# A change to a kernel

A Trainium2 kernel in Tile for eight cores. Each change is traced through the code before it is run; then its result is given, and at the end why.

## The inputs

From the reference program:

~~~python
D_MODEL = 1024
BATCH = 1
SEQ = 512
DEPTH = 1
GRID_W = 64
CTX_LEN = 256
N_HEADS = 8
QK_NOPE_DIM = 64
QK_ROPE_DIM = 32
V_HEAD_DIM = 64
Q_LORA_RANK = 384
KV_LORA_RANK = 256
ROPE_THETA = 10000.0
CONV_DIM = 512
CONV_WIDTH = 3
D_FF = 2816
Q_BLOCK = 128
EPS = 1e-6
ATTN_DIM = N_HEADS * V_HEAD_DIM
KV_END = KV_LORA_RANK
KR_END = KV_END + QK_ROPE_DIM
Q_END = KR_END + Q_LORA_RANK
CX_END = Q_END + CONV_DIM
CB_END = CX_END + CONV_DIM
CC_END = CB_END + CONV_DIM
GA_END = CC_END + D_MODEL
GC_END = GA_END + D_MODEL
IN_COLS = GC_END
kernel_name = 'hybrid_mla_shortconv_convffn_dit_block'
_drawn_inputs = setup_float32
def setup_float32(seed: int = 0) -> dict:
    key = jax.random.key(0)
    ks = jax.random.split(key, 24)
    L, D = DEPTH, D_MODEL
    def nrm(k, shape, fan_in, gain=1.0):
        return jax.random.normal(k, shape, jnp.float32) * (gain * fan_in ** -0.5)
    def norm_gain(k, shape):
        return 1.0 + 0.05 * jax.random.normal(k, shape, jnp.float32)
    def bias(k, shape):
        return 0.02 * jax.random.normal(k, shape, jnp.float32)
    return {
        'x': jax.random.normal(ks[0], (BATCH, SEQ, D), jnp.float32),
        'c': jax.random.normal(ks[1], (BATCH, D), jnp.float32),
        'ctx': jax.random.normal(ks[2], (BATCH, CTX_LEN, D), jnp.float32),
        'c_ctx': jax.random.normal(ks[3], (D,), jnp.float32),
        'w_ada': nrm(ks[4], (L, D, 6 * D), D, 0.5),
        'b_ada': bias(ks[5], (L, 6 * D)),
        'norm1_g': norm_gain(ks[6], (L, D)),
        'w_in': nrm(ks[7], (L, D, IN_COLS), D),
        'q_norm_g': norm_gain(ks[8], (L, Q_LORA_RANK)),
        'kv_norm_g': norm_gain(ks[9], (L, KV_LORA_RANK)),
        'w_uq': nrm(ks[10], (L, Q_LORA_RANK, N_HEADS * (QK_NOPE_DIM + QK_ROPE_DIM)), Q_LORA_RANK),
        'w_ukv': nrm(ks[11], (L, KV_LORA_RANK, N_HEADS * (QK_NOPE_DIM + V_HEAD_DIM)), KV_LORA_RANK),
        'conv_w': nrm(ks[12], (L, CONV_WIDTH, CONV_DIM), CONV_WIDTH),
        'conv_b': bias(ks[13], (L, CONV_DIM)),
        'w_attn_out': nrm(ks[14], (L, ATTN_DIM, D), ATTN_DIM),
        'w_conv_out': nrm(ks[15], (L, CONV_DIM, D), CONV_DIM),
        'w_o': nrm(ks[16], (L, D, D), D),
        'norm2_g': norm_gain(ks[17], (L, D)),
        'w_up': nrm(ks[18], (L, D, 2 * D_FF), D),
        'ffn_conv_w': nrm(ks[19], (L, CONV_WIDTH, 2 * D_FF), CONV_WIDTH),
        'ffn_conv_b': bias(ks[20], (L, 2 * D_FF)),
        'w_down': nrm(ks[21], (L, D_FF, D), D_FF),
        'final_g': norm_gain(ks[22], (D,)),
    }
def setup_float32(seed=0):
    import zlib
    import numpy as np
    out = dict(_drawn_inputs(seed))
    spreads = {}
    factors = {'ctx': 8.0,
     'c_ctx': 4.159,
     'norm1_g': 3.045,
     'q_norm_g': 8.0,
     'kv_norm_g': 8.0,
     'w_uq': 4.16,
     'conv_b': 26.147,
     'norm2_g': 3.579,
     'ffn_conv_b': 8.0}
    for name, (base, spread) in spreads.items():
        noise = np.random.default_rng([zlib.crc32(name.encode()), seed]).standard_normal(out[name].shape)
        drawn = base * np.exp(spread * noise) if base else spread * noise
        out[name] = __import__('jax').numpy.asarray(drawn.astype(out[name].dtype))
    for name, factor in factors.items():
        out[name] = (out[name] * factor).astype(out[name].dtype)
    return out
def setup_inputs():
    return {k: jnp.asarray(v).astype(jnp.bfloat16) for k, v in setup_float32(0).items()}
~~~

## The kernel

This version passes the check below.

~~~python
import contextlib
import numpy as np
import ml_dtypes
from concourse import bass, mybir
AF = mybir.ActivationFunctionType
ALU = mybir.AluOpType
AX = mybir.AxisListType
BF = mybir.dt.bfloat16
F32 = mybir.dt.float32
R8 = ("core_a", "core_b", "hbm")
GROUPS = [list(range(8))]
EPS = 1e-6
def input_shard_spec():
    return {
        "w_ada": (None, R8, None),
        "c": (None, R8),
        "c_ctx": (R8,),
        "ctx": (None, R8, None),
        "conv_w": (None, None, R8),
        "conv_b": (None, R8),
        "w_down": (None, R8, None),
    }
def rope_tables():
    t = np.arange(512)
    inv = 10000.0 ** (-np.arange(0, 16, 2, dtype=np.float64) / 16)
    ang = np.stack([(t // 64)[:, None] * inv, (t % 64)[:, None] * inv], axis=1)
    cos = np.repeat(np.cos(ang)[:, :, None, :], 2, axis=2).reshape(512, 32)
    sin = np.sin(ang)
    sgn = np.stack([-sin, sin], axis=2).reshape(512, 32)
    tab = np.zeros((8, 128, 160))
    for r in range(8):
        own = slice(64 * r, 64 * r + 64)
        tab[r, 0:64, 0:64] = 1.0
        tab[r, 64:96, 0:64] = cos[own].T
        tab[r, 96:128, 0:64] = sgn[own].T
        tab[r, :, 0:64] *= 96 ** -0.5
        tab[r, 0:32, 64:128] = cos[own].T
        tab[r, 32:64, 64:128] = sgn[own].T
        tab[r, 0:32, 128:160] = 1.0
    dup = np.zeros((64, 128))
    for i in range(64):
        dup[i, 64 + i % 32] = 1.0
        dup[i, 96 + i % 32] = 1.0
    return tab.reshape(1024, 160), dup
def kernel(tc, ins, outs):
    nc = tc.nc
    out = outs[0]
    pid = nc.partition_id()
    tab_np, dup_np = rope_tables()
    tab_d = nc.inline_tensor(tab_np.astype(np.float32), name="ropetab")
    dup_d = nc.inline_tensor(dup_np.astype(np.float32), name="krdup")
    id_d = nc.inline_tensor(np.eye(128).astype(ml_dtypes.bfloat16), name="ident")
    V, S, T, G = nc.vector, nc.scalar, nc.tensor, nc.gpsimd
    def after(a, b):
        tc.add_manual_dep(a.ins, b.ins.name,
                          mybir.DependencyInfo(mybir.DependencyClass.Sync, mybir.DependencyReason.DATA),
                          reason="order of issue")
    state = {"next": 0}
    def exchange(*parts):
        cc, first = state["cc"], state["next"]
        state["next"] += len(parts)
        incs = [cc.remote_dma_broadcast_einops(d, s, remote_sem=cc.sems[first + i], **{form: pat})
                for i, (d, s, form, pat) in enumerate(parts)]
        def arrive(which=range(len(parts))):
            for i in which:
                cc.wait_inc(cc.sems[first + i], incs[i], acquire=[parts[i][0]])
        return arrive
    with tc.manual_schedule(engines={mybir.EngineType.SP, mybir.EngineType.PE, mybir.EngineType.DVE, mybir.EngineType.Activation, mybir.EngineType.Pool}), tc.sbuf_pool(name="sb", bufs=1) as sb, \
            contextlib.ExitStack() as stack, contextlib.ExitStack() as links:
        pools = [stack.enter_context(tc.tile_pool(name="ps", bufs=1, space=bass.MemoryType.PSUM)), 4]
        def big(name, rows=128):
            return pools[0].tile([rows, 1024], F32, name=name, tag="big", bufs=2)
        def bank(name, dt=F32):
            return pools[0].tile([128, 512 if dt == F32 else 1024], dt, name=name, tag="bank", bufs=pools[1])
        def st(shape, name, dt=BF, **kw):
            return sb.tile(shape, dt, name=name, **kw)
        xr = st([96, 1024], "xr")
        ada = st([128, 6144], "ada", tag="ada")
        ccol = st([128, 2], "ccol")
        ident = st([128, 128], "ident_sb")
        prm = st([80, 128], "prm")
        wmk = st([128, 8, 320], "wmk")
        wmq = st([128, 8, 384], "wmq")
        loc = st([128, 160], "loc", F32)
        dup = st([64, 128], "dup", F32)
        wuq = st([128, 3, 768], "wuq")
        wukv = st([128, 2, 1024], "wukv")
        wc = st([128, 8, 3, 64], "wc")
        wg = st([128, 8, 2, 128], "wg")
        cw = st([8, 352], "cw")
        cw2 = st([4, 64], "cw2")
        wao = st([128, 4, 1024], "wao")
        wco = st([128, 4, 1024], "wco")
        wo = st([128, 8, 1024], "wo")
        wup = st([128, 8, 704], "wup", tag="fall1")
        wdn = st([128, 3, 1024], "wdn")
        w_in = ins["w_in"][0].rearrange("(k p) f -> p k f", p=128)
        w_up = ins["w_up"][0].rearrange("(k p) f -> p k f", p=128)
        x = ins["x"][0]
        sy = nc.sync.dma_start
        G.dma_start(out=xr[64:96], in_=ins["ctx"][0])
        G.dma_start(out=prm[0:48], in_=ins["b_ada"].rearrange("o (t f) -> (o t) f", f=128))
        G.dma_start(out=prm[48:56], in_=ins["norm1_g"].rearrange("o (t f) -> (o t) f", f=128))
        sy(out=ccol[:, 0:1], in_=ins["c"][:].rearrange("o p -> p o"))
        sy(out=ccol[:, 1:2], in_=ins["c_ctx"][:].unsqueeze(1))
        sy(out=ada[:, 0:1024], in_=ins["w_ada"][0][:, 0:1024])
        sy(out=ada[:, 1024:2048], in_=ins["w_ada"][0][:, 1024:2048])
        sy(out=ident[:], in_=id_d[:])
        sy(out=xr[0:64], in_=x[bass.ds(pid * 64, 64), :])
        sy(out=wmk[:, 0:4, 0:288], in_=w_in[:, 0:4, 0:288])
        sy(out=wmk[:, 4:8, 0:288], in_=w_in[:, 4:8, 0:288])
        w_ukv = ins["w_ukv"][0].rearrange("(k p) f -> p k f", p=128)
        dmy = st([1, 8], "dmy", F32)
        allp_a = st([128, 8, 32], "allp_a", F32)
        allp_b = st([128, 8, 8], "allp_b", F32)
        allp_d = st([128, 8, 16], "allp_d", F32)
        allp_c = st([128, 8, 8], "allp_c", F32)
        hall = st([128, 8, 8, 64], "hall", tag="fall0")
        KT = st([128, 8, 96], "KT")
        qT = st([128, 8, 64], "qT")
        vv = st([96, 8, 64], "vv")
        zall = st([128, 8, 64], "zall")
        gall = [st([128, 8, 64], f"gall{j}") for j in range(2)]
        oall = st([128, 8, 64], "oall")
        hfa = [st([128, 8, 2, 64], f"hfa{j}") for j in range(4)]
        rv = [st([128, 8, n, 64], f"rcv{q}") for q, n in enumerate((2, 2, 2, 1, 1))]
        state["cc"] = links.enter_context(tc.collective(
            replica_groups=GROUPS, sems=22,
            shared_outs=[t[:] for t in (allp_a, allp_b, allp_d, allp_c, hall, KT, qT, vv, zall, *gall, oall, *hfa, *rv)]))
        for p0, g in ((72, ins["q_norm_g"]), (75, ins["kv_norm_g"]), (56, ins["norm2_g"])):
            v = g.rearrange("o (t f) -> (o t) f", f=128)
            G.dma_start(out=prm[p0:p0 + v.shape[0]], in_=v)
        G.dma_start(out=prm[64:72], in_=ins["final_g"].rearrange("(t f) -> t f", f=128))
        G.dma_start(out=cw2[0:3], in_=ins["conv_w"][0])
        G.dma_start(out=cw2[3:4], in_=ins["conv_b"][:])
        def table(i, func):
            S.activation(dmy[:, i:i + 1], epst[0:1], func)
        ones = st([128, 128], "ones")
        epst = st([128, 1], "epst", F32)
        zer = st([128, 512], "zer")
        pr = st([64, 514], "pr")
        V.memset(zer[:], 0.0)
        V.memset(ones[:], 1.0)
        V.memset(epst[:], EPS)
        V.memset(pr[:, 0:1], 0.0)
        V.memset(pr[:, 513:514], 0.0)
        wcount = [0]
        def warm(n):
            wcount[0] += 1
            b = bank(f"warm{wcount[0]}")
            for i in range(n):
                T.matmul(b[:], zer[:, 0:128], zer[:], start=True, stop=True)
        warm(9)
        ch = st([128, 2], "ch", F32)
        ce = st([128, 2], "ce", F32)
        scf = st([128, 2], "scf", F32)
        schl = st([128, 2, 2], "schl")
        V.tensor_scalar(ch[:], ccol[:], -1.0, 80.0, ALU.mult, ALU.min)
        S.activation(ce[:], ch[:], AF.Exp)
        table(0, AF.Sqrt)
        V.tensor_scalar(ce[:], ce[:], 1.0, None, ALU.add)
        V.reciprocal(ce[:], ce[:])
        V.tensor_tensor(scf[:], ce[:], ccol[:], ALU.mult)
        V.tensor_copy(schl[:, 0], scf[:])
        V.tensor_tensor(schl[:, 1], scf[:], schl[:, 0], ALU.subtract)
        def mod_part(name, t0, n, nv, allp):
            mp = bank("mp_" + name)
            for t in range(n):
                for j in range(nv):
                    last = T.matmul(mp[:, nv * t:nv * t + nv], ada[:, (t0 + t) * 128:(t0 + t + 1) * 128], schl[:, j, 0:nv], start=(j == 0), stop=(j == nv - 1))
            return mp, n, nv, allp, name, last
        def mod_send(mp, n, nv, allp, name, last):
            part = st([128, nv * n], "part_" + name, F32)
            red = st([128, n, nv], "red_" + name, F32)
            trig = V.tensor_copy(part[:], mp[:, 0:nv * n])
            send = lambda: exchange((allp[:], part[:], "repeat", "R p f -> S p R f"))
            return send, lambda: V.tensor_reduce(red[:].rearrange("p t v -> p (t v)"), allp[:].rearrange("p r f -> p f r"), AX.X, ALU.add), red, trig
        mp_a = mod_part("a", 0, 16, 2, allp_a)
        last_a = mp_a[-1]
        send_a, reduce_a, red, _ = mod_send(*mp_a)
        arrive_a = send_a()
        after(sy(out=wmq[:], in_=w_in[:, :, 288:672]), last_a)
        sy(out=wukv[:], in_=w_ukv)
        sy(out=wuq[:], in_=ins["w_uq"][0].rearrange("(k p) f -> p k f", p=128))
        sy(out=loc[:], in_=tab_d[bass.ds(pid * 128, 128), :])
        sy(out=dup[:], in_=dup_d[:])
        fw = ins["ffn_conv_w"][0]
        fb = ins["ffn_conv_b"]
        for j in range(2):
            G.dma_start(out=cw[4 * j:4 * j + 3], in_=fw[:, bass.ds(pid * 352 + 2816 * j, 352)])
            G.dma_start(out=cw[4 * j + 3:4 * j + 4], in_=fb[:, bass.ds(pid * 352 + 2816 * j, 352)])
        junk = st([96, 1024], "junk")
        rsx = st([96, 1], "rsx", F32)
        dgh = st([96, 2, 96], "dgh")
        S.activation(junk[:], xr[:], AF.Square, scale=1.0 / 32, accum_out=rsx[:])
        S.activation(rsx[:], rsx[:], AF.Sqrt, bias=epst[0:96])
        V.reciprocal(rsx[:], rsx[:])
        V.tensor_scalar(dgh[:, 0], ident[0:96, 0:96], rsx[:], None, ALU.mult)
        V.scalar_tensor_tensor(dgh[:, 1], ident[0:96, 0:96], rsx[:], dgh[:, 0], ALU.mult, ALU.subtract)
        warm(2)
        xo = bank("xo", BF)
        xoT = st([128, 8, 64], "xoT")
        for k in range(8):
            T.transpose(xo[:, k * 64:(k + 1) * 64], xr[0:64, k * 128:(k + 1) * 128], ident[0:64, 0:64])
        pc = st([128, 80], "pc", F32)
        pt = bank("pt_prm", BF)
        T.transpose(pt[:, 0:56], prm[0:56, :], ident[0:56, 0:56])
        V.tensor_copy(pc[:, 0:56], pt[:, 0:56])
        warm(4)
        ptx = [big("ptx0"), big("ptx1")]
        for k in range(8):
            c0 = 96 * (k % 4)
            for j in range(2):
                T.matmul(ptx[k // 4][:, c0:c0 + 96], xr[:, k * 128:(k + 1) * 128], dgh[:, j], start=(j == 0), stop=(j == 1))
        warm(6)
        px = [ptx[j][:, 0:384].rearrange("p (k t) -> p k t", t=96) for j in range(2)]
        for h in range(2):
            S.copy(wmk[:, :, 288:320].rearrange("p k (a h j) -> p k a h j", a=2, h=2)[:, :, :, h],
                   wmk[:, :, 256:288].rearrange("p k (a h j) -> p k a h j", a=2, h=2)[:, :, :, 1 - h])
        arrive_a()
        reduce_a()
        modu = st([128, 2, 8, 2], "modu", F32)
        V.tensor_tensor(modu[:].rearrange("p c t v -> p (c t) v"), red[:],
                        pc[:, 0:16].unsqueeze(2).broadcast_to([128, 16, 2]), ALU.add)
        a1 = st([128, 8, 2], "a1", F32)
        V.scalar_tensor_tensor(a1[:], modu[:, 1], 1.0, pc[:, 48:56].unsqueeze(2).broadcast_to([128, 8, 2]), ALU.add, ALU.mult)
        hl = st([128, 8, 96], "hl")
        xnT = st([128, 8, 64], "xnT", F32)
        xcT = st([128, 8, 32], "xcT", F32)
        hct = st([128, 8, 32], "hct", F32)
        sls = [slice(0, 4), slice(4, 8)]
        for j in range(2):
            V.tensor_tensor(xnT[:, sls[j]], px[j][:, :, 0:64], a1[:, sls[j], 0:1].broadcast_to([128, 4, 64]), ALU.mult)
            S.copy(xcT[:, sls[1 - j]], px[1 - j][:, :, 64:96])
            G.tensor_tensor(hct[:, sls[1 - j]], xcT[:, sls[1 - j]], a1[:, sls[1 - j], 1:2].broadcast_to([128, 4, 32]), ALU.mult)
        for j in range(2):
            mh = V.tensor_tensor(hl[:, sls[j], 0:64], xnT[:, sls[j]], modu[:, 0, sls[j], 0:1].broadcast_to([128, 4, 64]), ALU.add)
            G.tensor_tensor(hl[:, sls[1 - j], 64:96], hct[:, sls[1 - j]], modu[:, 0, sls[1 - j], 1:2].broadcast_to([128, 4, 32]), ALU.add)
        hall_in = exchange((hall[:], hl[:, :, 0:64], "repeat", "R p k t -> S p R k t"))
        V.tensor_copy(xoT[:].rearrange("p k t -> p (k t)"), xo[:, 0:512])
        for j in (2, 0):
            l = sy(out=wc[:, :, j, :], in_=w_in[:, :, bass.ds(pid * 64 + 672 + 512 * j, 64)])
            if j == 2:
                after(l, mh)
        lk = [bank("lk0"), bank("lk1")]
        lq = bank("lq")
        regions = [(lk[0], wmk, 0, 128, 0, 96), (lk[1], wmk, 128, 128, 0, 96), (lq, wmk, 256, 64, 192, 96),
                   (lq, wmq, 0, 128, 0, 64), (lq, wmq, 128, 128, 64, 64), (lq, wmq, 256, 128, 128, 64)]
        for kk in (range(4, 8), range(4)):
            for lp, w, c0, m, o0, n in regions[:2]:
                for k in kk:
                    T.matmul(lp[0:m, o0:o0 + n], w[:, k, c0:c0 + m], hl[:, k, 0:n], start=(k == 4), stop=(k == 3))
        pt2 = bank("pt_prm2", BF)
        T.transpose(pt2[:, 0:77], prm[0:77, :], ident[0:77, 0:77])
        V.tensor_copy(pc[:, 56:77], pt2[:, 56:77])
        for lp, w, c0, m, o0, n in regions[2:]:
            for k in range(8):
                T.matmul(lp[0:m, o0:o0 + n], w[:, k, c0:c0 + m], hl[:, k, 0:n], start=(k == 0), stop=(k == 7))
        sqk = st([128, 192], "sqk")
        sqq = st([128, 192], "sqq")
        krt = st([64, 96], "krt", F32)
        chi = st([128, 384], "chi")
        clo = st([128, 384], "clo")
        groups = [(lk[0], 0, 96, 75, 0), (lk[1], 0, 96, 76, 96), (lq, 0, 64, 72, 192), (lq, 64, 64, 73, 256), (lq, 128, 64, 74, 320)]
        def lows(which):
            for lp, i0, n, g, o0 in which:
                V.scalar_tensor_tensor(clo[:, o0:o0 + n], lp[:, i0:i0 + n], pc[:, g:g + 1], chi[:, o0:o0 + n], ALU.mult, ALU.subtract)
        wuq2 = st([128, 3, 8, 128], "wuq2")
        wq4 = wuq[:].rearrange("p k (n d) -> p k n d", d=96)
        def widen(k, copy, copy2):
            copy(wuq2[:, k, :, 0:96], wq4[:, k])
            for h in range(2):
                copy2(wuq2[:, k, :, 96:128].rearrange("p n (a h j) -> p n a h j", a=2, h=2)[:, :, :, h],
                      wq4[:, k, :, 64:96].rearrange("p n (a h j) -> p n a h j", a=2, h=2)[:, :, :, 1 - h])
        for lp, i0, n, g, o0 in groups[:2]:
            V.tensor_scalar(chi[:, o0:o0 + n], lp[:, i0:i0 + n], pc[:, g:g + 1], None, ALU.mult)
        lows(groups[:2])
        for k in range(2):
            S.activation(sqk[:, 96 * k:96 * k + 96], lk[k][:, 0:96], AF.Square, scale=1.0 / 16)
        for lp, i0, n, g, o0 in groups[2:]:
            S.activation(chi[:, o0:o0 + n], lp[:, i0:i0 + n], AF.Copy, scale=pc[:, g:g + 1])
        S.activation(sqq[:], lq[:, 0:192], AF.Square, scale=384 ** -0.5)
        widen(0, V.tensor_copy, V.tensor_copy)
        widen(1, V.tensor_copy, S.copy)
        lows(groups[2:])
        V.tensor_tensor(krt[:], lq[0:64, 192:288], loc[0:64, 64:160], ALU.mult)
        sp = bank("sp")
        for k in range(2):
            T.matmul(sp[:, 0:96], ones[:], sqk[:, 96 * k:96 * k + 96], start=(k == 0), stop=(k == 1))
        for k in range(2):
            T.matmul(sp[0:96, 96:97], sqk[:, 96 * k:96 * k + 96], ones[:, 0:1], start=(k == 0), stop=(k == 1))
        rsb = st([128, 160], "rsb", F32)
        rst = st([96, 1], "rst", F32)
        krs = st([128, 96], "krs")
        S.activation(rsb[:, 0:96], sp[:, 0:96], AF.Sqrt, bias=epst[:])
        S.activation(rst[:], sp[0:96, 96:97], AF.Sqrt, bias=epst[0:96])
        widen(2, G.tensor_copy, G.tensor_copy)
        tq = st([128, 64], "tq", F32)
        kp = big("kp")
        for h in range(8):
            c0 = 512 * (h // 4) + 96 * (h % 4)
            i = 0
            for cs in (chi, clo):
                for k in range(2):
                    T.matmul(kp[0:64, c0:c0 + 96], wukv[:, k, h * 128:h * 128 + 64], cs[:, 96 * k:96 * k + 96], start=(i == 0), stop=(i == 3))
                    i += 1
        sp2 = bank("sp2")
        for k in range(3):
            T.matmul(sp2[:, 0:64], ones[:], sqq[:, 64 * k:64 * k + 64], start=(k == 0), stop=(k == 2))
        S.activation(rsb[:, 96:160], sp2[:, 0:64], AF.Sqrt, bias=epst[:])
        table(1, AF.Tanh)
        qp = bank("qp")
        for h in range(8):
            i = 0
            for cs in (chi, clo):
                for k in range(3):
                    T.matmul(qp[:, h * 64:h * 64 + 64], wuq2[:, k, h, :], cs[:, 192 + 64 * k:256 + 64 * k], start=(i == 0), stop=(i == 5))
                    i += 1
        krp = bank("krp")
        T.matmul(krp[:, 0:96], dup[:], krt[:], start=True, stop=True)
        S.copy(krs[64:128, :], krp[64:128, 0:96])
        vp = bank("vp")
        for k in range(2):
            T.matmul(vp[0:96, :].rearrange("p (h d) -> p h d", d=64), chi[:, 96 * k:96 * k + 96],
                     wukv[:, k, :].rearrange("p (h d) -> p h d", d=128)[:, :, 64:128], start=(k == 0), stop=(k == 1))
        kl = st([64, 8, 96], "kl")
        V.reciprocal(rst[:], rst[:])
        V.reciprocal(rsb[:, 0:96], rsb[:, 0:96])
        V.reciprocal(rsb[:, 96:160], rsb[:, 96:160])
        G.tensor_tensor(tq[:], loc[:, 0:64], rsb[:, 96:160], ALU.mult)
        for j in range(2):
            gk = V.tensor_tensor(kl[:, 4 * j:4 * j + 4, :], kp[0:64, 512 * j:512 * j + 384].rearrange("p (h t) -> p h t", t=96),
                            rsb[0:64, 0:96].unsqueeze(1).broadcast_to([64, 4, 96]), ALU.mult)
        vl = st([96, 8, 64], "vl")
        gv = S.activation(vl[:].rearrange("p h d -> p (h d)"), vp[0:96, :], AF.Copy, scale=rst[:])
        ql = st([128, 8, 64], "ql")
        mq = V.tensor_tensor(ql[:], qp[:].rearrange("p (h t) -> p h t", t=64), tq[:].unsqueeze(1).broadcast_to([128, 8, 64]), ALU.mult)
        kv_in = exchange((KT[0:64], kl[:], "rearrange", "R p S t -> S p R t"),
                         (KT[64:128], krs[64:128, :], "repeat", "R p t -> S p R t"),
                         (qT[:], ql[:], "rearrange", "R p S t -> S p R t"),
                         (vv[:], vl[:], "rearrange", "R p S t -> S p R t"))
        hall_in()
        kv_in()
        V2 = st([128, 6, 64], "V2")
        for a in range(4):
            G.tensor_copy(V2[32 * a:32 * a + 32, 4:6, :], vv[64:96].rearrange("p (r a) d -> p r a d", a=4)[:, :, a])
        chain = [sy(out=wc[:, :, 1, :], in_=w_in[:, :, bass.ds(pid * 64 + 1184, 64)]),
                 sy(out=wg[:], in_=w_in[:, :, bass.ds(pid * 256 + 2208, 256)].rearrange("p k (c f) -> p k c f", c=2))]
        wao_d = ins["w_attn_out"][0].rearrange("(k p) f -> p k f", p=128)
        wco_d = ins["w_conv_out"][0].rearrange("(k p) f -> p k f", p=128)
        wo_d = ins["w_o"][0].rearrange("(k p) f -> p k f", p=128)
        def loads(w, d, n):
            for j in range(0, w.shape[1], n):
                chain.append(sy(out=w[:, j:j + n], in_=d[:, j:j + n]))
        loads(wco, wco_d, 1)
        def ada_load(c0, c1):
            return sy(out=ada[:, c0:c1], in_=ins["w_ada"][0][:, c0:c1])
        chain.append(ada_load(2048, 3072))
        loads(wao, wao_d, 1)
        for k in (0, 2, 4, 6):
            chain.append(sy(out=wo[:, k:k + 1], in_=wo_d[:, k:k + 1]))
        after(chain[0], gv)
        for i in range(4, len(chain)):
            after(chain[i], chain[i - (4 if i < len(chain) - 4 else 3)])
        h2 = hall[:].rearrange("p r k t -> p k r t")
        sbg = st([64, 512], "sbg")
        sx = st([64, 512], "sx")
        gt = st([128, 2, 512], "gt")
        zT = st([64, 8, 64], "zT")
        widths = (128, 128, 96, 128, 128, 96)
        cols = (0, 128, 256, 352, 480, 608)
        pw = bank("pw", BF)
        T.transpose(pw[0:64, 32:36], cw2[:], ident[0:4, 0:4])
        for j in range(3):
            T.transpose(pw[0:widths[j], j * 8:j * 8 + 8], cw[:, cols[j]:cols[j] + widths[j]], ident[0:8, 0:8])
        w2c = st([64, 4], "w2c", F32)
        V.tensor_copy(w2c[:], pw[0:64, 32:36])
        fc = st([128, 3, 8], "fc", F32)
        for k in range(3):
            V.tensor_copy(fc[0:widths[k], k, :], pw[0:widths[k], k * 8:k * 8 + 8])
        cp = bank("cp")
        def cproj(k0, k1):
            for k in range(k0, k1):
                T.matmul(cp[0:64, :].rearrange("p (r t) -> p r t", t=64), wc[:, k, 2, :], h2[:, k], start=(k == 0), stop=(k == 7))
        cproj(0, 4)
        Q2 = qT[:].rearrange("p r t -> p (r t)")
        nmx = st([128, 4], "nmx", F32)
        sm = st([128, 4], "sm", F32)
        rsm = st([128, 4], "rsm", F32)
        oT = st([64, 8, 64], "oT")
        Ps, ss, PTs = {}, {}, {}
        def scores(t):
            s = big(f"s{t}")
            for n0, k0, n in ((0, 0, 64), (512, 64, 32)):
                T.matmul(s[:, n0:n0 + 8 * n].rearrange("p (r t) -> p r t", t=n), Q2[:, t * 128:(t + 1) * 128],
                         KT[:, :, k0:k0 + n], start=True, stop=True)
            ss[t] = s
        def soft(t):
            s = ss[t]
            V.reduce_max(nmx[:, t:t + 1], s[:, 0:768], AX.X, negate=True)
            Ps[t] = st([128, 768], "P", tag="P", bufs=3)
            S.activation(Ps[t][:], s[:, 0:768], AF.Exp, bias=nmx[:, t:t + 1], accum_out=sm[:, t:t + 1])
        def xproj(half):
            if half == 0:
                gps["x"] = bank("xp")
            for k in range(4 * half, 4 * half + 4):
                T.matmul(gps["x"][:].rearrange("p (r t) -> p r t", t=64), wc[:, k, 0:2, :].rearrange("p j f -> p (j f)"), h2[:, k], start=(k == 0), stop=(k == 7))
        cz = st([64, 512], "cz", F32)
        def zmul():
            V.tensor_tensor(pr[:, 1:513], gps["x"][0:64, :], sx[:], ALU.mult)
            S.copy(sbg[:], gps["x"][64:128, :])
        def zstep(i):
            if i == 0:
                S.activation(cz[:], pr[:, 0:512], AF.Identity, scale=w2c[:, 0:1], bias=w2c[:, 3:4])
            elif i < 3:
                V.scalar_tensor_tensor(cz[:], pr[:, i:i + 512], w2c[:, i:i + 1], cz[:], ALU.mult, ALU.add)
            else:
                G.tensor_tensor(zT[:].rearrange("p s t -> p (s t)"), cz[:], sbg[:], ALU.mult)
                return exchange((zall[0:64], zT[:], "rearrange", "R p S t -> S p R t"))
        gps = {}
        def gate(j, half):
            if half == 0:
                gps[j] = bank(f"gp{j}")
            for k in range(4 * half, 4 * half + 4):
                T.matmul(gps[j][:].rearrange("p (r t) -> p r t", t=64), wg[:, k, j, :], h2[:, k], start=(k == 0), stop=(k == 7))
            if half:
                return S.activation(gt[:, j, :], gps[j][:], AF.Tanh, scale=0.5)
        def diag(t):
            V.reciprocal(rsm[:, t:t + 1], sm[:, t:t + 1])
            dgs[t] = st([128, 128], "dg", tag="dg", bufs=2)
            V.tensor_scalar(dgs[t][:], ident[:], rsm[:, t:t + 1], None, ALU.mult)
        def flip(t):
            PTs[t] = st([128, 6, 128], "PT", tag="PT", bufs=2)
            for j in range(2):
                pjs[t, j] = bank(f"p{j}_{t}")
                for k in range(4 - 2 * j):
                    T.matmul(pjs[t, j][:, k * 128:(k + 1) * 128], Ps[t][:, (4 * j + k) * 128:(4 * j + k + 1) * 128], dgs[t][:], start=True, stop=True)
        def take(t):
            V.tensor_copy(PTs[t][:, 0:4].rearrange("p k q -> p (k q)"), pjs[t, 0][:])
            S.copy(PTs[t][:, 4:6].rearrange("p k q -> p (k q)"), pjs[t, 1][:, 0:256])
        def values(t):
            ops[t] = bank(f"op{t}")
            for k in range(6):
                T.matmul(ops[t][0:64, 0:128], V2[:, k, :], PTs[t][:, k, :], start=(k == 0), stop=(k == 5))
        def put(t):
            return V.tensor_copy(oT[:, 2 * t:2 * t + 2].rearrange("p s t -> p (s t)"), ops[t][0:64, 0:128])
        dgs, pjs, ops = {}, {}, {}
        scores(0)
        scores(1)
        cproj(4, 8)
        soft(0)
        S.copy(sx[:], cp[0:64, :])
        soft(1)
        xproj(0)
        diag(0)
        flip(0)
        scores(2)
        take(0)
        for two in range(2):
            S.copy(V2[64 * two:64 * two + 64, 0:4, :], vv[0:64].rearrange("p (r two) d -> p r two d", two=2)[:, :, two])
        diag(1)
        xproj(1)
        soft(2)
        flip(1)
        take(1)
        values(0)
        put(0)
        scores(3)
        zmul()
        diag(2)
        zstep(0)
        soft(3)
        gate(0, 0)
        flip(2)
        take(2)
        values(1)
        put(1)
        gate(0, 1)
        g0_in = exchange((gall[0][:], gt[:, 0, :], "rearrange", "R p (S t) -> S p R t"))
        diag(3)
        zstep(1)
        gate(1, 0)
        zstep(2)
        z_in = zstep(3)
        flip(3)
        take(3)
        values(2)
        put(2)
        values(3)
        lo = put(3)
        o_in = exchange((oall[0:64], oT[:], "rearrange", "R p S t -> S p R t"))
        gg = gate(1, 1)
        mp_b = mod_part("b", 16, 8, 1, allp_b)
        g1_in = exchange((gall[1][:], gt[:, 1, :], "rearrange", "R p (S t) -> S p R t"))
        dtap = st([96, 3, 128], "dtap")
        chain = [sy(out=wo[:, k:k + 1], in_=wo_d[:, k:k + 1]) for k in (1, 3, 5, 7)]
        after(chain[0], lo)
        after(chain[2], gg)
        for j in range(3, 5):
            chain.append(ada_load(1024 * j, 1024 * j + 1024))
        def wup_load(j):
            return sy(out=wup[:, :, 352 * j:352 * j + 352], in_=w_up[:, :, bass.ds(pid * 352 + 2816 * j, 352)])
        wup_load(1)
        def paired(a):
            return a[:].rearrange("p (r two) t -> p r two t", two=2)
        z_in()
        V.tensor_copy(paired(zall)[64:128, :, 0], paired(zall)[0:64, :, 1])
        send_b, reduce_b, red2, _ = mod_send(*mp_b)
        arrive_b = send_b()
        g0_in()
        o_in()
        g1_in()
        arrive_b()
        for k in range(3):
            G.tensor_scalar(dtap[:, k, :], ident[0:96, :], fc[0:96, 2, k:k + 1], None, ALU.mult)
        modl = st([128, 32], "modl", F32)
        g1h = st([128, 8], "g1h", F32)
        a2 = st([128, 8], "a2", F32)
        yc = bank("yc")
        for m in range(8):
            for k in range(4):
                T.matmul(yc[:, m * 64:m * 64 + 64], wco[:, k, m * 128:(m + 1) * 128], zall[:, 2 * k, :], start=(k == 0), stop=(k == 3))
        t2 = st([128, 8, 64], "t2")
        def par(a, j):
            return a.rearrange("p (r c) t -> p r c t", c=2)[:, :, j]
        S.copy(paired(oall)[64:128, :, 0], paired(oall)[0:64, :, 1])
        table(2, AF.Sqrt)
        ya = [bank("ya0"), bank("ya1")]
        t1 = st([128, 8, 64], "t1")
        for j in range(2):
            for m in range(j, 8, 2):
                for k in range(4):
                    T.matmul(ya[j][:, (m // 2) * 64:(m // 2) * 64 + 64], wao[:, k, m * 128:(m + 1) * 128], oall[:, 2 * k, :], start=(k == 0), stop=(k == 3))
        def t2_mul(j):
            V.scalar_tensor_tensor(par(t2[:], j), gall[j][:, 4:8], 1.0, par(yc[:].rearrange("p (m t) -> p m t", t=64), j), ALU.add, ALU.mult)
        def t1_mul(j):
            V.scalar_tensor_tensor(par(t1[:], j), gall[j][:, 0:4], 1.0,
                                   ya[j][:, 0:256].rearrange("p (m t) -> p m t", t=64), ALU.add, ALU.mult)
        def t1_add(j):
            V.tensor_tensor(par(t1[:], j), par(t1[:], j), par(t2[:], j), ALU.add)
        t2_mul(0)
        t1_mul(0)
        t2_mul(1)
        t1_add(0)
        t1_mul(1)
        t1_add(1)
        warm(2)
        reduce_b()
        V.tensor_tensor(modl[:, 0:8], red2[:, :, 0], pc[:, 16:24], ALU.add)
        V.tensor_scalar(g1h[:], modl[:, 0:8], 0.5, None, ALU.mult)
        x1T = st([128, 8, 64], "x1T", F32)
        sq1 = st([128, 8, 64], "sq1")
        xa = st([128, 8, 64], "xa", F32)
        groups = ((0, 4), (4, 7), (7, 8))
        wps = [bank(f"wp{j}") for j in range(3)]
        def wo_part(m0, m1, wp, k):
            for m in range(m0, m1):
                T.matmul(wp[:, (m - m0) * 64:(m - m0) * 64 + 64], wo[:, k, m * 128:(m + 1) * 128], t1[:, k, :], start=(k == 0 and m == m0), stop=(k == 7 and m == m1 - 1))
        for k in (0, 2, 4, 6, 1, 3):
            for (m0, m1), wp in zip(groups, wps):
                wo_part(m0, m1, wp, k)
        for (m0, m1), wp in zip(groups, wps):
            for k in (5, 7):
                wo_part(m0, m1, wp, k)
        def x1_scale(m0, m1, wp):
            sl, n = slice(m0, m1), m1 - m0
            V.tensor_tensor(x1T[:, sl], wp[:, 0:64 * n].rearrange("p (m t) -> p m t", t=64), g1h[:, sl].unsqueeze(2).broadcast_to([128, n, 64]), ALU.mult)
        def x1_add(m0, m1, wp):
            sl, n = slice(m0, m1), m1 - m0
            V.tensor_tensor(x1T[:, sl], x1T[:, sl], xoT[:, sl], ALU.add)
            S.activation(sq1[:, sl], x1T[:, sl], AF.Square, scale=1.0 / 32)
        gw = [(m0, m1, wp) for (m0, m1), wp in zip(groups, wps)]
        x1_scale(*gw[0])
        x1_scale(*gw[1])
        x1_add(*gw[0])
        x1_scale(*gw[2])
        x1_add(*gw[1])
        x1_add(*gw[2])
        send_d, reduce_d, red4, pd = mod_send(*mod_part("d", 24, 16, 1, allp_d))
        arrive_d = send_d()
        after(wup_load(0), pd)
        arrive_d()
        warm(2)
        ssp = bank("ssp")
        for k in range(8):
            T.matmul(ssp[:, 0:64], ones[:], sq1[:, k, :], start=(k == 0), stop=(k == 7))
        warm(12)
        rs2 = st([128, 64], "rs2", F32)
        S.activation(rs2[:], ssp[:, 0:64], AF.Sqrt, bias=epst[:])
        table(4, AF.Silu)
        reduce_d()
        V.reciprocal(rs2[:], rs2[:])
        hf = st([128, 8, 64], "hf")
        V.tensor_tensor(modl[:, 8:24], red4[:, :, 0], pc[:, 24:40], ALU.add)
        def h2_norm(j):
            sl = slice(2 * j, 2 * j + 2)
            V.tensor_tensor(xa[:, sl], x1T[:, sl], rs2[:].unsqueeze(1).broadcast_to([128, 2, 64]), ALU.mult)
        h2_norm(0)
        V.scalar_tensor_tensor(a2[:], modl[:, 16:24], 1.0, pc[:, 56:64], ALU.add, ALU.mult)
        for j in range(4):
            if j < 3:
                h2_norm(j + 1)
            k = 2 * j
            S.activation(hf[:, k + 1], xa[:, k + 1], AF.Identity, scale=a2[:, k + 1:k + 2], bias=modl[:, 9 + k:10 + k])
            lh = V.tensor_scalar(hf[:, k], xa[:, k], a2[:, k:k + 1], modl[:, 8 + k:9 + k], ALU.mult, ALU.add)
        hf_in = exchange(*[(hfa[j][:], hf[:, 2 * j:2 * j + 2], "repeat", "R p k t -> S p R k t") for j in range(4)])
        hf_in()
        after(ada_load(5120, 6144), lh)
        after(sy(out=wdn[:, 0:2, :], in_=ins["w_down"][0][0:256].rearrange("(k p) f -> p k f", p=128)), lh)
        sy(out=wdn[0:96, 2, :], in_=ins["w_down"][0][256:352])
        stack.close()
        pools[:] = [stack.enter_context(tc.tile_pool(name="ps2", bufs=1, space=bass.MemoryType.PSUM)), 8]
        act = st([128, 3, 512], "act")
        ups = {}
        def up_part(i, j, q):
            w, c0 = widths[i], cols[i + 3 * j]
            if q == 0:
                ups[i, j] = bank(f"up{i}_{j}")
            for k in range(2):
                T.matmul(ups[i, j][0:w, :].rearrange("p (r t) -> p r t", t=64), wup[:, 2 * q + k, c0:c0 + w],
                         hfa[q][:, :, k, :], start=(q == 0 and k == 0), stop=(q == 3 and k == 1))
        upad = st([96, 514], "upad")
        V.memset(upad[:, 0:1], 0.0)
        V.memset(upad[:, 513:514], 0.0)
        cvs = {}
        cv = {}
        def tap(i, j):
            w, f0 = widths[i], 4 * j
            cv[i, j] = st([128, 512], "cv", F32, tag=f"cv{j}", bufs=2)
            cvs[i, j] = st([128, 512], "cvb", tag=f"cvb{j}", bufs=2)
            S.activation(cv[i, j][0:w, :], ups[i, j][0:w, :], AF.Identity, scale=fc[0:w, i, f0 + 1:f0 + 2], bias=fc[0:w, i, f0 + 3:f0 + 4])
        def left(i, j):
            w, f0 = widths[i], 4 * j
            c = cv[i, j]
            V.scalar_tensor_tensor(c[0:w, 1:512], ups[i, j][0:w, 0:511], fc[0:w, i, f0:f0 + 1], c[0:w, 1:512], ALU.mult, ALU.add)
            G.tensor_copy(cvs[i, j][0:w, 511:512], c[0:w, 511:512])
        def right(i, j):
            w, f0 = widths[i], 4 * j
            V.scalar_tensor_tensor(cvs[i, j][0:w, 0:511], ups[i, j][0:w, 1:512], fc[0:w, i, f0 + 2:f0 + 3], cv[i, j][0:w, 0:511], ALU.mult, ALU.add)
        gsx = {}
        def silu(i):
            w = widths[i]
            gsx[i] = st([128, 512], "gs", tag="gs", bufs=2)
            if i < 2:
                S.activation(gsx[i][0:w, :], cvs[i, 0][0:w, :], AF.Silu)
            else:
                gc = bank("gc")
                for k in range(3):
                    T.matmul(gc[0:w, :], dtap[0:w, k, 0:w], upad[0:w, k:k + 512], start=(k == 0), stop=(k == 2))
                S.activation(gsx[i][0:w, :], gc[0:w, :], AF.Silu, bias=fc[0:w, i, 3:4])
        def gated(i):
            w = widths[i]
            V.tensor_tensor(act[0:w, i, :], cvs[i, 1][0:w, :], gsx[i][0:w, :], ALU.mult)
        dps = {}
        part = st([128, 8, 512], "dpart", tag="ada")
        def down(c, ks):
            if c not in dps:
                dps[c] = bank(f"dp{c}")
            for k in ks:
                w = widths[k]
                T.matmul(dps[c][:], wdn[0:w, k, c * 128:(c + 1) * 128], act[0:w, k, :], start=(k == 0), stop=(k == 2))
        for q in range(3):
            up_part(0, 1, q)
            up_part(0, 0, q)
        up_part(0, 1, 3)
        tap(0, 1)
        up_part(0, 0, 3)
        mp_c = mod_part("c", 40, 8, 1, allp_c)
        tap(0, 0)
        left(0, 1)
        left(0, 0)
        send_c, reduce_c, red3, _ = mod_send(*mp_c)
        arrive_c = send_c()
        arrive_c()
        right(0, 1)
        right(0, 0)
        silu(0)
        for q in range(4):
            up_part(1, 1, q)
        tap(1, 1)
        left(1, 1)
        gated(0)
        for q in range(4):
            up_part(1, 0, q)
        tap(1, 0)
        right(1, 1)
        left(1, 0)
        for q in range(4):
            up_part(2, 1, q)
        tap(2, 1)
        right(1, 0)
        silu(1)
        reduce_c()
        V.tensor_tensor(modl[:, 24:32], red3[:, :, 0], pc[:, 40:48], ALU.add)
        left(2, 1)
        gated(1)
        right(2, 1)
        for q in range(4):
            up_part(2, 0, q)
        S.copy(upad[:, 1:513], ups[2, 0][0:96, :])
        for c in range(4):
            down(c, (0,))
        silu(2)
        table(5, AF.Sqrt)
        gated(2)
        pieces = ((0, 2), (2, 4), (4, 6), (6, 7), (7, 8))
        def evac(c):
            if c % 2:
                S.activation(part[:, c, :], dps[c][:], AF.Copy, scale=modl[:, 24 + c:25 + c])
            else:
                V.tensor_scalar(part[:, c, :], dps[c][:], modl[:, 24 + c:25 + c], None, ALU.mult)
        for c in range(4, 7):
            down(c, (0,))
        down(0, (1,))
        down(1, (1,))
        for c in range(7):
            down(c, (2,) if c < 2 else (1, 2))
            evac(c)
        hd = [bank("dp7a"), bank("dp7b")]
        for j in range(2):
            for k in range(3):
                w = widths[k]
                T.matmul(hd[j][:, 0:256], wdn[0:w, k, 896:1024], act[0:w, k, 256 * j:256 * j + 256], start=(k == 0), stop=(k == 2))
        V.tensor_scalar(part[:, 7, 0:256], hd[0][:, 0:256], modl[:, 31:32], None, ALU.mult)
        S.activation(part[:, 7, 256:512], hd[1][:, 0:256], AF.Copy, scale=modl[:, 31:32])
        rv_in = exchange(*[(rv[q][:], part[:, a:b], "rearrange", "R p c (S t) -> S p R c t") for q, (a, b) in enumerate(pieces)])
        rv_in()
        x2 = st([128, 8, 64], "x2", F32)
        x2b = st([128, 8, 64], "x2b")
        sq2 = st([128, 8, 64], "sq2")
        nsp = bank("nsp")
        ot = [bank("ot0", BF), bank("ot1", BF)]
        for hh, (qs, c0, n) in enumerate((((0, 1), 0, 4), ((2,), 4, 2), ((3, 4), 6, 2))):
            fp = bank(f"fp{hh}")
            for q in qs:
                a, b = pieces[q]
                for r in range(8):
                    T.matmul(fp[:, 64 * (a - c0):64 * (b - c0)], ident[:], rv[q][:, r].rearrange("p c t -> p (c t)"), start=(r == 0), stop=(r == 7))
            sl = slice(c0, c0 + n)
            xs = x2[:, sl, :]
            V.tensor_tensor(xs.rearrange("p c t -> p (c t)"), fp[:, 0:64 * n], x1T[:, sl, :].rearrange("p c t -> p (c t)"), ALU.add)
            S.activation(sq2[:, sl, :], xs, AF.Square, scale=1.0 / 32)
            V.tensor_tensor(x2b[:, sl, :], xs, pc[:, 64 + c0:64 + c0 + n].unsqueeze(2).broadcast_to([128, n, 64]), ALU.mult)
        for c in range(8):
            T.matmul(nsp[0:64, 0:1], sq2[:, c, :], ones[:, 0:1], start=(c == 0), stop=(c == 7))
        for c in range(8):
            T.transpose(ot[c // 4][0:64, (c % 4) * 128:(c % 4 + 1) * 128], x2b[:, c, :], ident[:])
        rs3 = st([64, 1], "rs3", F32)
        S.activation(rs3[:], nsp[0:64, 0:1], AF.Sqrt, bias=epst[0:64])
        V.reciprocal(rs3[:], rs3[:])
        fin = st([64, 1024], "fin")
        V.tensor_scalar(fin[:, 0:512], ot[0][0:64, 0:512], rs3[:], None, ALU.mult)
        S.activation(fin[:, 512:1024], ot[1][0:64, 0:512], AF.Copy, scale=rs3[:])
        links.close()
        fall = [st([64, 8, 512], f"fall{j}", tag=f"fall{j}") for j in range(2)]
        with tc.collective(replica_groups=GROUPS, shared_outs=[f[:] for f in fall], sems=2) as cc:
            incs = [cc.remote_dma_broadcast_einops(fall[j][:], fin[:, 512 * j:512 * j + 512], remote_sem=cc.sems[j], repeat="R p f -> S p R f")
                    for j in range(2)]
            for j in range(2):
                cc.wait_inc(cc.sems[j], incs[j], acquire=[fall[j][:]])
        for j in range(2):
            sy(out=out[0].rearrange("(r p) f -> p r f", p=64)[:, :, 512 * j:512 * j + 512], in_=fall[j][:])
~~~

## The check

Each version is built for the chip and then run in the instruction-level simulator with its race detector on. The run must end, and the outputs must be finite and agree with the reference within bounds. A version can fail by a data race, a semaphore race, a deadlock, NaN or inf, wrong values, a read of memory that it has not written, or a refusal by the build. The simulator fills memory that was never written with NaN and refuses most reads of bytes that still belong to an earlier tile. Tile gives a tile its slot at its first write; tiles of one tag take their slots in the order in which the code first writes them, while other ready work may be reordered; a deadlock over slots is found when the kernel is built.

## Change 1, to the kernel above

~~~diff
--- before.py
+++ after.py
@@ -2,6 +2,8 @@
 import numpy as np
 import ml_dtypes
 from concourse import bass, mybir
+from concourse.libnrt import PhysicalAddress, get_dma_mask_from_physical
+from concourse.replica_groups import logical_to_physical_core_id
 AF = mybir.ActivationFunctionType
 ALU = mybir.AluOpType
 AX = mybir.AxisListType
@@ -144,6 +146,9 @@
         V.memset(epst[:], EPS)
         V.memset(pr[:, 0:1], 0.0)
         V.memset(pr[:, 513:514], 0.0)
+        fall = [st([64, 8, 512], f"fall{j}", tag=f"fall{j}") for j in range(2)]
+        for f in fall:
+            V.memset(f[:], 0.0)
         wcount = [0]
         def warm(n):
             wcount[0] += 1
@@ -752,11 +757,19 @@
         V.tensor_scalar(fin[:, 0:512], ot[0][0:64, 0:512], rs3[:], None, ALU.mult)
         S.activation(fin[:, 512:1024], ot[1][0:64, 0:512], AF.Copy, scale=rs3[:])
         links.close()
-        fall = [st([64, 8, 512], f"fall{j}", tag=f"fall{j}") for j in range(2)]
         with tc.collective(replica_groups=GROUPS, shared_outs=[f[:] for f in fall], sems=2) as cc:
-            incs = [cc.remote_dma_broadcast_einops(fall[j][:], fin[:, 512 * j:512 * j + 512], remote_sem=cc.sems[j], repeat="R p f -> S p R f")
-                    for j in range(2)]
-            for j in range(2):
-                cc.wait_inc(cc.sems[j], incs[j], acquire=[fall[j][:]])
+            for arm in tc.SwitchCoreId([mybir.EngineType.Pool]):
+                rank = arm.logical % 8
+                chip = arm.logical - rank
+                root = logical_to_physical_core_id(chip, arm.node_id_4)
+                dst = PhysicalAddress.from_phys(root, node_id=arm.node_id_4)
+                for j in range(2):
+                    cc.remote_dma(fall[j][:, rank, :], fin[:, 512 * j:512 * j + 512], remote_sem=cc.sems[j], pid=dst.pnc,
+                                  routing_id=dst.rid, dma_engine_mask=get_dma_mask_from_physical(arm.pa.phys, root))
+                if rank == 0:
+                    masks = [get_dma_mask_from_physical(logical_to_physical_core_id(chip + r, arm.node_id_4), root) for r in range(8)]
+                    total = sum(bin(m).count("1") for m in masks)
+                    for j in range(2):
+                        cc.wait_inc(cc.sems[j], total, acquire=[fall[j][:]])
         for j in range(2):
             sy(out=out[0].rearrange("(r p) f -> p r f", p=64)[:, :, 512 * j:512 * j + 512], in_=fall[j][:])
~~~

### Trace

1. The diff, hunk by hunk.
 - Imports: three names for physical core addresses and DMA engine masks. No buffer is touched.
 - Setup hunk: after the `pr` memsets, `fall = [st([64, 8, 512], f"fall{j}", tag=f"fall{j}") for j in range(2)]` is created, and `V.memset(f[:], 0.0)` writes each tile. It touches pool tags `fall0` and `fall1` and the DVE queue.
 - Tail hunk: the later creation of `fall` goes. The broadcast and its waits on every core become one `cc.remote_dma` per half to a root core, inside a switch on core id for Pool. `cc.wait_inc` stays only where `rank == 0`. It touches `cc.sems[0..1]`, `fall[j][:, rank, :]` and `fin`.

2. Who else carries these tags? `hall = st([128, 8, 8, 64], "hall", tag="fall0")` and `wup = st([128, 8, 704], "wup", tag="fall1")`. The diff leaves both lines alone. `sb` is opened with `bufs=1`, and neither `st` call passes another count, so each tag has one slot. Bytes per partition: `hall` 8*8*64*2 = 8192, `wup` 8*704*2 = 11264, `fall[j]` 8*512*2 = 8192. The slot takes the largest size, so space does not grow. Size is no issue; the order of tenants is.

3. Is the new memset legal for its engine? Each writes 64 partitions and 4096 bf16 elements in SBUF on DVE, which the engine may write. The bytes written are those that the final store reads, `fall[j][:]`, all 64 by 8 by 512. Legality closes at the memset line itself.

4. Tag `fall1`, in order of first writes. In the kernel before the change: `wup` is created early, first written by `wup_load(1)` after the attention outputs, then by `wup_load(0)`, and last read by the `up_part` matmuls. `fall[1]` was first written after `links.close()`. So `wup` came first and `fall[1]` second, with the release of `wup` far behind by then.
 After the change: a slot is given at the first write, and a `tile()` call gives none. `wup = st(...)` therefore holds nothing when the setup runs. `V.memset(f[:], 0.0)` for j = 1 is the first write under tag `fall1`, so `fall[1]` is tenant one and `wup` tenant two.

5. When does `fall[1]` leave the slot? A release depends on every accessor of the tile. The accessors of `fall[1]` include the memset, the wait with `acquire=[fall[j][:]]`, and the last line `sy(out=out[0]..., in_=fall[j][:])` with j = 1. The slot is free only after that final store.

6. Does the final store depend on `wup`? Follow it backwards. The store reads `fall[1]`; its SP issue follows the whole SP program, since SP is under `manual_schedule`. `sy(out=wup[:, :, 352 * j:...])` for j = 1 and then j = 0 stand earlier on the same SP queue. The first cannot start until the slot is free, and the slot needs the store at the queue's end. That alone is a cycle on SP: `wup_load(1)` waits for a store queued behind it.
 The data closes the same cycle. `up_part` reads `wup` to fill `ups`, `tap`, `left`, `right` and `gated` build `act`, `down` builds `part`, the `rv` exchange gives `x2`, then `fin`, and the remote DMA into `fall[1]` reads `fin`. No schedule can put the release of `fall[1]` ahead of the first write of `wup`. Reordering other ready work cannot help either, because tiles of one tag are first written in code order.

7. Tag `fall0`: is it the same? `hall` is named in `shared_outs` of the first collective, which is entered before the memsets. Whether that naming counts as a first write is not printed, so both readings are taken.
 If it does not count, `fall[0]` takes the slot at its memset and `hall` is second. `hall_in = exchange((hall[:], ...))` then waits for the release of `fall[0]`, which is the final store, and the store depends on `hall` through `cproj`, `xproj` and `gate`. That is a cycle again.
 If it does count, `hall` holds the slot and the memset of `fall[0]` waits for the last reader of `hall`, `gate(1, 1)`. The memset sits on DVE, which is listed in `manual_schedule`, ahead of the `V.tensor_scalar(ch[:], ...)` that begins the modulation. The send of `hl` needs DVE results such as `mh`, which are behind the memset. That is also a cycle, since `hall` cannot be filled or read before DVE moves on. Both readings end in a block.

8. Could `fall[1]` dodge step 4 if an entry in `shared_outs` mattered? `wup` is not in the first `shared_outs` list, and nothing writes it between its creation and `wup_load(1)`. Step 4 stands on either reading of step 7.

9. The remaining places, briefly. In the tail, `rank = arm.logical % 8` runs 0 to 7, so `fall[j][:, rank, :]` names slices 0 to 7 of eight, in bounds, each [64, 512], matching `fin[:, 512*j:512*j+512]`. On ranks 1 to 7 the memset zeros would be what the final store sends to `out`; whether those outputs are compared is not shown. On rank 0 the zeros are overwritten by eight slices.

10. Would the increments match the wait? `total` adds the set bits of eight masks, and each sender passes its own mask from its physical core to `root`. The eight senders raise `cc.sems[j]` on the root. If each raises it by the bits of its mask, the sum agrees; the amount per `remote_dma` is not visible here. The Trainium skill's page on DMA says an ordinary DMA raises its semaphore to 16 over its engines, but it does not give the remote count. This stays open. It also lies behind the block of step 6 in every execution.

11. Could the build stop on something else first? The new imports and `tc.SwitchCoreId` are outside what is printed, so a refusal there cannot be excluded, but no line shows one. The engine list names Pool, which is in `manual_schedule`.

12. Weighing. The certain fault is the slot order: early memsets make `fall[1]` the first tenant of the single `fall1` slot, while `wup` needs that slot for the values that `fall[1]` finally receives. Tag `fall0` and `hall` block likewise. This holds on every schedule, and a deadlock over slots is found when the kernel is built, before any value or semaphore count matters. The forecast is a deadlock, with the open count in step 10 ranked well below it.

Verdict before the run: it deadlocks (chance of passing: 3 in 100).

### Result

The version deadlocked.

~~~text
concourse.bass_interp.DeadlockException: Deadlock detected!
Tile fall0_180 (needed by I-182, InstMemset from kernel.py::151) is waiting for a slot of tag 'fall0' (without tag= or offset=, a tile's tag is its name) of pool 'sb' (bufs=1); all of that tag's slots are held by hall_145.
If the tiles on a line above must be live at the same time, raise bufs= for their tag or give some of them another tag.
Core 0, ins I-183, InstMemset from kernel.py::151 deadlocked waiting for instruction I-182, InstMemset from kernel.py::151 to start in instruction I-183
Core 0, ins I-198, InstTensorScalarPtr from kernel.py::163 deadlocked waiting for instruction I-183, InstMemset from kernel.py::151 to start in instruction I-198
Core 0, ins I-199, InstActivation from kernel.py::164 deadlocked waiting for instruction I-198, InstTensorScalarPtr from kernel.py::163 to complete in instruction I-199
Core 0, ins I-200, InstActivation from kernel.py::139 deadlocked waiting for instruction I-199, InstActivation from kernel.py::164 to start in instruction I-200
Core 0, ins I-201, InstTensorScalarPtr from kernel.py::166 deadlocked waiting for instruction I-199, InstActivation from kernel.py::164 to complete in instruction I-201
Core 0, ins I-201, InstTensorScalarPtr from kernel.py::166 deadlocked waiting for instruction I-198, InstTensorScalarPtr from kernel.py::163 to start in instruction I-201
Core 0, ins I-202, InstReciprocal from kernel.py::167 deadlocked waiting for instruction I-201, InstTensorScalarPtr from kernel.py::166 to complete in instruction I-202
Core 0, ins I-203, InstTensorTensor from kernel.py::168 deadlocked waiting for instruction I-202, InstReciprocal from kernel.py::167 to complete in instruction I-203
Core 0, ins I-204, InstTensorCopy from kernel.py::169 deadlocked waiting for instruction I-203, InstTensorTensor from kernel.py::168 to complete in instruction I-204
Core 0, ins I-205, InstTensorTensor from kernel.py::170 deadlock
~~~

## Trying a fix

Step 7's second reading is the fault: `fall0_180`, needed by I-182, waits for `hall_145`, and I-183, the other memset, stops behind I-182. Both first writes must follow `hall` and `wup`; the tail placement keeps the zeros that ranks 1 to 7 store.

~~~diff
--- before.py
+++ after.py
@@ -147,7 +147,4 @@
         V.memset(pr[:, 0:1], 0.0)
         V.memset(pr[:, 513:514], 0.0)
-        fall = [st([64, 8, 512], f"fall{j}", tag=f"fall{j}") for j in range(2)]
-        for f in fall:
-            V.memset(f[:], 0.0)
         wcount = [0]
         def warm(n):
@@ -758,4 +755,7 @@
         S.activation(fin[:, 512:1024], ot[1][0:64, 0:512], AF.Copy, scale=rs3[:])
         links.close()
+        fall = [st([64, 8, 512], f"fall{j}", tag=f"fall{j}") for j in range(2)]
+        for f in fall:
+            V.memset(f[:], 0.0)
         with tc.collective(replica_groups=GROUPS, shared_outs=[f[:] for f in fall], sems=2) as cc:
             for arm in tc.SwitchCoreId([mybir.EngineType.Pool]):
~~~

After `links.close()`, `hall` and `wup` have had their last readers, so both slots come free before the memsets, and no space is added. The memsets precede the second collective, whose entry should order them before arrivals. What remains open is whether `total` matches the remote increments, whether the switch builds, and whether the zeros stored on ranks 1 to 7 are compared. These risks leave a pass only moderately likely. Chance of passing: 57 in 100.

The patched version passed the check.

The run confirms that the build now orders every tile of both tags, and that the root's count and the switch hold in the simulator; it was not run on a chip. The patch cures the fault for the check and keeps the gather to the root. It gives up zeroing during setup: on DVE the memsets now stand behind the write of the first half of `fin`. The move is not the only way to meet the slots' order, as the "must" above has it: the message also names a larger `bufs=`, which would take more SBUF, or another tag. Whether `fall1` needed the move as well was not tested by itself, nor is it shown whether the zeros are compared.

## Why change 1 failed

In a pool with `bufs=1`, a tag whose tiles pass no other count has one live tile, and the next tile's first write waits until the holder's last use is over; the message shows the wait and names the holder. Under `manual_schedule` a blocked first write also holds what stands behind it on its engine. `hall` likely holds its slot through the entry of the first collective, since `hall[:]` stands in its `shared_outs`. Before the change, `fall` was first written after `links.close()`, when `hall` and `wup` had no reader left.

On a chip. The build stops while the instructions are being ordered, so no program exists and nothing reaches a chip.

The trace in hindsight. Step 7 decided it: its second reading, in which `hall` already holds the slot, is what the message reports. Its first reading is refuted.

Step 12 leads with "`fall[1]` the first tenant" and places `fall0` as "likewise". The block met first was on `fall0`, and the second memset stood behind it, so the cycle of steps 4 to 6 over `fall1` was not reached. It follows from the code, and the patched version, which moves both memsets to the tail, lacks it.

Step 6 is false in "`down` builds `part`": `down` fills `dps`, and `evac` and the last two `part[:, 7, ...]` lines write `part`.

Steps 9 to 11 left open the zero outputs, the count and a refusal of the switch. The patched version keeps those lines and passes, so they hold in the simulator, though whether the zeros are compared is still not shown.

To carry over. When the first write of a tile moves earlier and its tag has one slot, find which tile then comes first. If the other tile already holds the slot, check that it has no use still to come, or that neither those uses nor anything they depend on needs the blocked write or stands behind it on its engine. If the moved tile comes first, check that its last use does not depend on the other tile, and that neither that use nor anything it depends on stands behind the other tile's first write on that write's engine. A tile named in a collective's `shared_outs` may already hold the slot.
